# A change to a kernel

A Trainium2 kernel in raw Bass. Each change is traced through the code before it is run; then its result is given, and at the end why.

## The inputs

From the reference program:

~~~python
D_MODEL = 1024
BATCH = 1
SEQ = 512
DEPTH = 2
N_HEADS = 16
N_KV_HEADS = 2
HEAD_DIM = 64
GROUP = N_HEADS // N_KV_HEADS
ROT_DIM = HEAD_DIM // 4
ROPE_THETA = 500000.0
WINDOW = 128
BLOCK = 128
CONV_CH = D_MODEL // 2
CONV_WIDTH = 31
D_FF = -(-(8 * D_MODEL) // (3 * 256)) * 256
EPS = 1e-6
Q_W = N_HEADS * HEAD_DIM
KV_W = N_KV_HEADS * HEAD_DIM
IN_W = Q_W + 2 * KV_W + 2 * CONV_CH + 2 * D_MODEL
SPLITS = tuple(int(s) for s in np.cumsum([Q_W, KV_W, KV_W, CONV_CH, CONV_CH, D_MODEL])[:])
DEPTH_2 = 1
EXPAND = 2
D_MIX = EXPAND * D_MODEL
D_SSD = D_MIX // 2
D_SB = D_MIX - D_SSD
N_SSD_HEADS = D_SSD // HEAD_DIM
N_SB_HEADS = D_SB // HEAD_DIM
SSD_GROUPS = 2
SSD_STATE = 128
CONV_WIDTH_2 = 4
D_CONV = D_SSD + 2 * SSD_GROUPS * SSD_STATE
SSD_CHUNK = 128
SB_BLOCK = 128
D_FF_2 = -(-8 * D_MODEL // (3 * 256)) * 256
N_MOD = 6
IN_SPLITS = [int(s) for s in np.cumsum([D_SSD, D_CONV, N_SSD_HEADS, D_SB, D_SB])]
D_IN_PROJ = IN_SPLITS[-1] + D_SB
def setup_inputs(seed=0):
    out = dict(first_inputs(seed))
    for name, value in second_inputs(seed + 1).items():
        if name != "x":
            out[name + "_2"] = value
    return out
def setup_inputs(seed=0):
    import zlib
    import numpy as np
    out = dict(_drawn_inputs(seed))
    spreads = {}
    factors = {'norm_mix': 4.391,
     'q_norm': 8.0,
     'k_norm': 8.0,
     'sinks': 8.0,
     'conv_b': 2.93,
     'conv_ln_g': 5.027,
     'conv_ln_b': 5.571,
     'norm_ffn': 2.827,
     'b_ada_2': 5.878,
     'norm1_w_2': 8.0,
     'conv_b_2': 64.0,
     'd_skip_2': 200.0,
     'ssd_norm_w_2': 173.07,
     'q_norm_w_2': 80.627,
     'k_norm_w_2': 86.918,
     'norm2_w_2': 22.727}
    for name, (base, spread) in spreads.items():
        noise = np.random.default_rng([zlib.crc32(name.encode()), seed]).standard_normal(out[name].shape)
        drawn = base * np.exp(spread * noise) if base else spread * noise
        out[name] = __import__('jax').numpy.asarray(drawn.astype(out[name].dtype))
    for name, factor in factors.items():
        out[name] = (out[name] * factor).astype(out[name].dtype)
    return out
~~~

## The kernel

This version passes the check below. Parts that the changes do not touch are left out, as marked.

~~~python
import concourse.bass as bass
from concourse import mybir
from contextlib import ExitStack
F32, F32R, BF16 = mybir.dt.float32, mybir.dt.float32r, mybir.dt.bfloat16
ACT, ALU = mybir.ActivationFunctionType, mybir.AluOpType
AX = mybir.AxisListType
P, T, D = 128, 512, 1024
KT = D // P
BLK = T // P
DEPTH = 2
HD, NH = 64, 16
FT = 22
CT, TAPS = 4, 31
# ... lines 14 to 21 left out
def columns(spec):
    at, out = 0, {}
# ... lines 24 to 27 left out
LAYER_PARAMS, LAYER_COLS = columns([("norm_mix", KT), ("norm_ffn", KT), ("qk_gain", 9), ("sink", NH),
                                    ("conv_w", CT * TAPS), ("conv_b", CT), ("ln_g", CT), ("ln_b", CT)])
XT = 12
MIX_PARAMS, MIX_COLS = columns([("c", KT), ("b_ada", 48), ("norm1", KT), ("norm2", KT), ("conv_w", XT * 4),
# ... lines 32 to 34 left out
CONSTS, N_CONSTS = columns([("ident", P), ("ones", P), ("halves", 64), ("later", P), ("keep", P), ("swap", P),
                            ("cos", T), ("sin", T)])
def build(nc, x_t, stream, ada, params, consts, masks, spreads, out_t):
    ctx = ExitStack()
    with ctx:
        def sb(name, shape, dt=F32, on=ctx):
            return on.enter_context(nc.sbuf_tensor(name, shape, dt))
        def stage(name):
            return ctx.enter_context(nc.semaphore(name))
        x = sb("x", [P, KT, T])
        with ExitStack() as region:
            sb("above_ada", [P, 3, D], F32, region)
            ada_w, ada_acc = sb("ada_w", [P, 2, D], F32, region), sb("ada_acc", [P, 3, D], F32, region)
        hh, hl = sb("hh", [P, KT, T], F32R), sb("hl", [P, KT, T], F32R)
        raw = sb("raw", [P, RR, D])
        wh, wl = sb("wh", [P, RW, D], F32R), sb("wl", [P, RW, D], F32R)
        tmp = sb("tmp", [P, 6, T])
# ... lines 52 to 54 left out
        rstd, root = sb("rstd", [P, T]), sb("root", [P, T])
        rstd_q, rstd_k = root[0:NH, :], rstd[0:NH, :]
        cond = sb("cond", [P, KT])
# ... lines 58 to 64 stand in the diff
        touched = row_max[:, 1, 0:1]
        den, sink_exp, rden = sb("den", [P, 2, 4]), sb("sink_exp", [P, 2, 4]), sb("rden", [P, 2, 4])
        with ExitStack() as region:
            q = sb("q", [P, KT, T], F32, region)
            th = sb("th", [P, 2, KT, T], F32, region)
            prob = sb("prob", [P, 2, 4, 2 * P], F32, region)
            prob_t = sb("prob_t", [P, 2, 4, P], F32, region)
            k = sb("k", [P, T], F32, region)
            v_t, v = sb("v_t", [P, T], F32, region), sb("v", [P, BLK, P], F32, region)
            glu = sb("glu", [P, CT, T + TAPS - 1], F32, region)
# ... lines 75 to 77 left out
        with ExitStack() as region:
            mh, ml = sb("mh", [P, KT, T], F32R, region), sb("ml", [P, KT, T], F32R, region)
            sb("pad_gate_a", [P, KT, T], F32, region)
            ch, cl = sb("ch", [P, CT, T], F32R, region), sb("cl", [P, CT, T], F32R, region)
        with ExitStack() as region:
            ah, al = sb("ah", [P, FT * T], F32R, region), sb("al", [P, FT * T], F32R, region)
        with ExitStack() as region:
            xc = sb("xc", [P, XT, T], F32, region)
            xg = sb("xg", [P, BLK, D], F32, region)
            z = sb("z", [P, KT, T], F32, region)
            cb = sb("cb", [P, 2, T], F32, region)
            carried = sb("carried", [P, 3, D], F32, region)
            with ExitStack() as before_heads:
# ... lines 91 to 100 stand in the diff
            with ExitStack() as early:
                spread2 = sb("spread2", [NH, 8, P], F32, early)
            sp1 = sb("sp1", [P, 2048], F32, region)
            sl_ = sb("ssd_l", [P, KT, T], F32R, region)
            q2, k2 = sb("q2", [P, KT, T], F32, region), sb("k2", [P, KT, T], F32, region)
            v2 = sb("v2", [P, BLK, D], F32, region)
            ls1 = sb("ls1", [P, 1280], F32, region)
        bank = ctx.enter_context(nc.psum_tensor("bank", [P, 8, T], F32))
        flat = bank[:, :, :].rearrange("p a t -> p (a t)")
        tmp_flat = tmp[:, :, :].rearrange("p a t -> p (a t)")
        SB_AT, SB_ALL = {0: 0, 1: 512, 3: 896, 2: 1024}, 1280
# ... lines 112 to 127 left out
        lin_free = stage("lin_free")
# ... lines 129 to 141 left out
        xn_ready = stage("xn_ready")
        xc_conv, xc_ready = stage("xc_conv"), stage("xc_ready")
        dt_log, neg_a_ready, dt_ready, dt_turned, dt_acs_ready = (stage(n) for n in ("dt_log", "neg_a_ready", "dt_ready", "dt_turned", "dt_acs_ready"))
# ... lines 145 to 151 stand in the diff
            stage(n) for n in ("logit_ready", "score_out", "abs_ready", "log1p_ready", "soft_ready", "cum_ready", "arg_ready", "weight_ready", "o_ready", "oh_ready", "ol_ready"))
        pool_linked, pool_conv = stage("pool_linked"), stage("pool_conv")
        mean_out, gated = stage("mean_out"), stage("gated")
# ... lines 155 to 161 left out
        def par_l(l, name, j=0, n=1):
            at = l * LAYER_COLS + LAYER_PARAMS[name][0] + j
            return par[:, at:at + n]
        def par_m(name, j=0, n=1, rows=P):
            at = DEPTH * LAYER_COLS + MIX_PARAMS[name][0] + j
            return par[0:rows, at:at + n]
        def cst_of(name):
            at, n = CONSTS[name]
            return cst[:, at:at + n]
        ident, ones, swap, halves = cst_of("ident"), cst_of("ones"), cst_of("swap"), cst_of("halves")
        cos, sin = cst_of("cos"), cst_of("sin")
        later, keep = cst_of("later"), cst_of("keep")
        SQ_MIX, SQ_QK, SQ_LN, SQ_FFN, SQ_LAYER = 0, 8, 17, 21, 29
        M_U, M_K, M_KSPREAD, M_KSWAP, M_V, M_VT, M_CO, M_GU, M_LAYER = 0, 8, 12, 15, 26, 28, 29, 37, 81
# ... lines 176 to 178 left out
        ROOTS = 5
        KSUM, QSUM = 4, 16
        CB, MB, SB, RB = C_BLOCK2, DEPTH * M_LAYER, DEPTH * SQ_LAYER, ROOTS * DEPTH
        M_XBC, M_DT, M_Z, M_SQ, M_OUT = 0, 12, 13, 21, 37
        S_NORM1, S_SSD, S_HEADS, S_NORM2 = 0, 8, 16, 32
# ... lines 184 to 188 left out
        def ssd_tile_done(h):
            done = SSD_FIRST + SSD_STEP * (h + 1) // KT
            return done - 1 if done > SSD_FIRST + SSD_STEP * h // KT else None
# ... lines 192 to 197 stand in the diff
        block = ctx.enter_context(nc.Block())
        @block.sync
        def _(sp):
# ... lines 201 to 220 left out
        def _(pool):
            def rest(c, slot, raw_slot):
                pool.wait_ge(hi_ready, c + 1)
                nc.gpsimd.tensor_tensor(wl[:, slot, :], raw[:, raw_slot, :], wh[:, slot, :].bitcast(F32),
                                        ALU.subtract).then_inc(lo_ready, 1)
# ... lines 226 to 237 left out
            def tap(l, j):
# ... lines 239 to 246 left out
                if j == TAPS - 1:
                    pool.wait_ge(pool_linked, added)
                    nc.gpsimd.tensor_scalar(acc, acc, 0.5, par_l(l, "conv_b"), ALU.mult, ALU.add).then_inc(pool_conv, 1)
# ... lines 250 to 265 left out
        def _(act):
            links = [0]
            def link(instruction):
                links[0] += 1
                instruction.then_inc(act_linked, 1)
                act.wait_ge(act_linked, links[0])
# ... lines 272 to 282 left out
            def square(item, src):
                if item >= 2:
                    act.wait_ge(sq_used, item - 1)
                af(tmp[:, item % 2, :], src, ACT.Square).then_inc(sq_ready, 1)
            def root_of(item, dst, src, mean):
                act.wait_ge(sq_used, item)
                af(dst, src, ACT.Sqrt, bias=eps[0:src.shape[0], :], scale=mean).then_inc(root_ready, 1)
            def root_of_sum(n):
                act.wait_ge(sum_ready, n)
                if n <= N1:
                    af(root[:, :], bank[:, 4, :], ACT.Sqrt, bias=eps[:, :], scale=1.0 / D).then_inc(root_ready, 1)
                else:
                    af(rms[:, :], bank[:, 4, 0:BLK], ACT.Sqrt, bias=eps[:, :], scale=1.0 / D).then_inc(root_ready, 1)
# ... lines 296 to 299 left out
            af(cond[:, :], par_m("c", 0, KT), ACT.Silu).then_inc(cond_ready, 1)
            round_chunk(0, False)
            for l in range(DEPTH):
# ... lines 303 to 342 left out
                def exps(g):
# ... lines 344 to 349 left out
                    for i in range(4):
                        kv, at = i // 2, n * NH + 2 * (2 * j + i % 2) + i // 2
# ... lines 352 to 354 left out
                    af(sink_exp[:, g % 2, :], sink_arg[:, g % 2, :], ACT.Exp).then_inc(exp_ready, 1)
                exps(0)
                for g in range(16):
                    n, j = group(g)
                    if g == 14:
                        act.wait_ge(ln_summed, l + 1)
                        af(root[:, :], bank[:, 6, :], ACT.Sqrt, bias=eps[:, :], scale=1.0 / (CT * P)).then_inc(root_ready, 1)
# ... lines 362 to 398 left out
                with act.Fori(0, FT // 2) as i:
                    for p in range(2):
# ... lines 401 to 405 left out
                        af(ah[:, bass.ts(i * 2 + p, T)], tmp[:, 4 + p, :], ACT.Copy).then_inc(ah_ready, 1)
# ... lines 407 to 433 left out
            link(af(touched[:, :], eps[:, :], ACT.Sqrt))
            for t in range(KT):
                act.wait_ge(x_new, XN - 8 + t + 1)
                square(SB + S_NORM1 + t, x[:, t, :])
# ... lines 438 to 444 stand in the diff
                act.wait_ge(xc_conv, i + 1)
                af(xc[:, i, :], xc[:, i, :], ACT.Silu, bias=par_m("conv_b", i)).then_inc(xc_ready, 1)
            round_chunk(CB + B_DT + RW)
            act.wait_ge(lin_free, MB + M_DT + 1)
            link(af(acs_t[:, :], dt_t[:, :], ACT.Abs))
            link(af(acs_t[:, :], acs_t[:, :], ACT.Exp, scale=-1.0))
            af(acs_t[:, :], acs_t[:, :], ACT.Ln, bias=1.0).then_inc(dt_log, 1)
            for t in range(KT):
                act.wait_ge(used, CB + B_Z + t + 1)
                round_chunk(CB + B_Z + t + RW)
                if t == 3:
# ... lines 456 to 458 left out
                    af(to_end[:, :, :], to_end[:, :, :], ACT.Exp).then_inc(end_exp, 1)
# ... lines 460 to 462 left out
                if t == 0:
                    act.wait_ge(lin_free, MB + M_Z)
                af(z[:, t, :], bank[:, (MB + M_Z + t) % 4, :], ACT.Silu).then_inc(lin_free, 1)
            def copy_v(t):
                act.wait_ge(used, CB + B_V + t + 1)
                if t >= 2:
                    act.wait_ge(v2_turned, t - 1)
                af(v_tmp[t % 2][:, :], bank[:, 6, :], ACT.Copy).then_inc(v2_copied, 1)
                round_chunk(CB + B_V + t + RW)
# ... lines 472 to 493 stand in the diff
            put_v(KT - 1)
            root_of(SB + S_SSD + 4, root[:, :], bank[:, 4, :], 1.0 / (D // 2))
            act.wait_ge(rstd_ready, RB + 2)
            root_of(SB + S_SSD + 8, root[:, :], bank[:, 5, :], 1.0 / (D // 2))
# ... lines 498 to 501 left out
            for i in range(16):
                act.wait_ge(used, CB + B_Q + i + 1)
                round_chunk(CB + B_Q + i + RW)
                act.wait_ge(lin_free, MB + M_SQ + i + 1)
# ... lines 506 to 512 left out
            def weights(h):
                act.wait_ge(arg_ready, h + 1)
                af(soft[h % 2], soft[h % 2], ACT.Exp).then_inc(weight_ready, 1)
# ... lines 516 to 541 left out
            with act.Fori(0, FT // 2) as i:
                for p in range(2):
# ... lines 544 to 548 left out
                    af(ah[:, bass.ts(i * 2 + p, T)], tmp[:, 4 + p, :], ACT.Copy).then_inc(ah_ready, 1)
# ... lines 550 to 554 left out
        def _(dve):
            links = [0]
            tt, ts, stt = nc.vector.tensor_tensor, nc.vector.tensor_scalar, nc.vector.scalar_tensor_tensor
            roots = [0]
            def link(instruction):
                links[0] += 1
                instruction.then_inc(dve_linked, 1)
                dve.wait_ge(dve_linked, links[0])
            def invert(dst, src):
                roots[0] += 1
                dve.wait_ge(root_ready, roots[0])
                nc.vector.reciprocal(dst, src).then_inc(rstd_ready, 1)
                dve.wait_ge(rstd_ready, roots[0])
            def add_square(item, t):
# ... lines 569 to 571 left out
                if t == 1:
                    tt(root[:, :], tmp[:, item % 2, :], tmp[:, 1 - item % 2, :], ALU.add).then_inc(sq_used, 2)
                else:
                    dve.wait_ge(sq_used, item + t)
                    tt(root[:, :], root[:, :], tmp[:, (item + t) % 2, :], ALU.add).then_inc(sq_used, 1)
            nc.vector.memset(eps[:, :], EPS).then_inc(eps_ready, 1)
            dve.wait_ge(params_in, 16)
            for l in range(DEPTH):
                c0, m0 = l * C_LAYER, l * M_LAYER
                def gained_rest(nu, t, gain):
                    dve.wait_ge(hh_ready, 8 * nu + t + 1)
                    stt(hl[:, t, :], x[:, t, :], gain, hh[:, t, :].bitcast(F32), ALU.mult, ALU.subtract).then_inc(hl_ready, 1)
# ... lines 584 to 587 left out
                def modulation():
                    dve.wait_ge(mod_sum, l + 1)
                    tt(mod[:, 24 * l:24 * l + 24], bank[:, 0, 0:24], par_m("b_ada", 24 * l, 24), ALU.add).then_inc(mod_ready, 1)
                if l == 0:
# ... lines 592 to 596 left out
                    nc.vector.tensor_copy(ident_bf[:, :], ident).then_inc(consts_ready, 1)
# ... lines 598 to 704 left out
                for g in range(16):
# ... lines 706 to 724 left out
                    if g == 12:
# ... lines 726 to 729 left out
                        tt(tmp[:, 5, :], tmp[:, 4, :], tmp[:, 5, :], ALU.add).then_inc(conv_summed, 1)
                    if g == 13:
# ... lines 732 to 734 left out
                        tt(tmp[:, 0, :], tmp[:, 0, :], tmp[:, 4, :], ALU.add).then_inc(sq_used, CT)
# ... lines 736 to 738 left out
                for t in range(CT):
                    dve.wait_ge(ch_ready, CT * l + t + 1)
                    tt(cl[:, t, :], conv[:, t, :], ch[:, t, :].bitcast(F32), ALU.subtract).then_inc(cl_ready, 1)
                dve.wait_ge(pv_out, 16 * l + 16)
                def merged_rest(m):
                    dve.wait_ge(mh_ready, KT * l + m + 1)
                    stt(ml[:, m, :], tmp[:, 4 + m % 2, :], 0.5, mh[:, m, :].bitcast(F32), ALU.mult, ALU.subtract).then_inc(ml_ready, 1)
                for m in range(KT):
# ... lines 747 to 750 left out
                    stt(tmp[:, 2 + s, :], th[:, 0, m, :], 1.0, bank[:, (M_CO + m) % 4, :], ALU.add, ALU.mult).then_inc(lin_free, 1)
# ... lines 752 to 755 left out
                    tt(tmp[:, 4 + s, :], tmp[:, 2 + s, :], q[:, m, :], ALU.add).then_inc(merged, 1)
                merged_rest(KT - 1)
                for t in range(KT):
                    dve.wait_ge(used, c0 + C_WO + t + 1)
                    tt(x[:, t, :], x[:, t, :], bank[:, t % 4, :], ALU.add).then_inc(x_new, 1)
# ... lines 761 to 767 left out
                with dve.Fori(0, FT // 2) as i:
                    for p in range(2):
# ... lines 770 to 780 left out
                        tt(al[:, bass.ts(i * 2 + p, T)], tmp[:, 4 + p, :], ah[:, bass.ts(i * 2 + p, T)].bitcast(F32), ALU.subtract).then_inc(al_ready, 1)
                dve.wait_ge(cond_ready, 1)
                for a in range(24):
# ... lines 784 to 786 left out
                    if kk:
                        stt(acc, w, c_k, acc, ALU.mult, ALU.add).then_inc(ada_used, 1)
                    else:
                        ts(acc, w, c_k, None, ALU.mult).then_inc(ada_used, 1)
                    dve.wait_ge(ada_used, 24 * l + a + 1)
                for t in range(KT):
# ... lines 793 to 796 left out
                    tt(x[:, t, :], x[:, t, :], bank[:, t, :], ALU.add).then_inc(x_new, 1)
# ... lines 798 to 807 left out
            def scaled_tiles(nu, shift, half):
                n = nu - N1
                link(stt(mod_gain[:, n, :], mod[:, shift + 8:shift + 16], 1.0, par_m(half, 0, KT), ALU.add, ALU.mult))
                ts(q_gain[:, :], par_m("q_gain"), HD ** -0.5, None, ALU.mult).then_inc(mod_ready, 1)
# ... lines 812 to 819 left out
                for t in range(KT):
# ... lines 821 to 823 left out
                    tt(hl[:, t, :], tmp[:, 4 + t % 2, :], hh[:, t, :].bitcast(F32), ALU.subtract).then_inc(hl_ready, 1)
            dve.wait_ge(mod_ready, 2)
            scaled_tiles(N1, 0, "norm1")
            link(nc.vector.memset(pre[:, :, 0:3], 0.0))
            for i in range(XT):
                s = i % 2
                dve.wait_ge(used, CB + B_XBC + i + 1)
                nc.vector.tensor_copy(pre[:, s, 3:], bank[:, (MB + M_XBC + i) % 4, :]).then_inc(lin_free, 1)
                dve.wait_ge(lin_free, MB + M_XBC + i + 1)
                link(ts(xc[:, i, :], pre[:, s, 0:T], par_m("conv_w", 4 * i), None, ALU.mult))
                for j in range(1, 4):
                    last = stt(xc[:, i, :], pre[:, s, j:j + T], par_m("conv_w", 4 * i + j), xc[:, i, :], ALU.mult, ALU.add)
                    if j < 3:
# ... lines 837 to 851 stand in the diff
            dve.wait_ge(dt_acs_ready, 1)
            dt_n, acs_n = dt_acs[:, 0, :, :], dt_acs[:, 1, :, :]
            dve.wait_ge(end_ready, 1)
            tt(to_end[:, :, :].rearrange("p a b -> p (a b)"), bank[:, 5, 0:BLK * NH], acs_n.rearrange("p a b -> p (a b)"), ALU.subtract).then_inc(end_diff, 1)
            for g in range(2):
                dve.wait_ge(cb_ready, g + 1)
                tt(cb[:, g, :].rearrange("p (a b) -> p a b", a=BLK), bank[:, 6, :].rearrange("p (a b) -> p a b", a=BLK) if g == 0 else bank[:, 7, :].rearrange("p (a b) -> p a b", a=BLK),
                                 keep.unsqueeze(1).to_broadcast([P, BLK, P]), ALU.mult).then_inc(cb_out, 1)
            for u in range(8):
                b, hf = u // 2, u % 2
                dve.wait_ge(xs_turned, u + 1)
                tt(xg[:, b, hf * T:hf * T + T].rearrange("p (a b) -> p a b", b=HD),
                                   bank[:, 4 + u % 4, :].rearrange("p (a b) -> p a b", b=HD),
                                   dt_n[:, b, 8 * hf:8 * hf + 8].unsqueeze(2).to_broadcast([P, 8, HD]), ALU.mult).then_inc(xg_ready, 1)
# ... lines 866 to 869 left out
            for b in range(3):
                if b:
                    dve.wait_ge(state_ready, b)
                tt(heads_of(xd[:, :]), heads_of(xg[:, b, :]), per_head(to_end[:, b, :]), ALU.mult).then_inc(xd_ready, 1)
                dve.wait_ge(state_ready, b + 1)
                st = bank[:, 4 + 2 * (b % 2):6 + 2 * (b % 2), :].rearrange("p a b -> p (a b)")
                if b == 0:
                    nc.vector.tensor_copy(carried[:, 0, :], st).then_inc(state_out, 1)
                else:
                    dve.wait_ge(state_out, b)
# ... lines 880 to 909 stand in the diff
            invert(rstd[:, :], root[:, :])
            invert(tmp[:, 2, :], root[:, :])
            for t in range(KT):
                stt(z[:, t, :], z[:, t, :], par_m("ssd_norm", t), rstd[:, :] if t < 4 else tmp[:, 2, :], ALU.mult, ALU.mult).then_inc(y_normed, 1)
            for t in range(KT):
                dve.wait_ge(ssdh_ready, t + 1)
                tt(sl_[:, t, :], z[:, t, :], sh_[:, t, :].bitcast(F32), ALU.subtract).then_inc(ssdl_ready, 1)
            def norm_head(i):
                dst, gain = (q2[:, i, :], q_gain[:, :]) if i < 8 else (k2[:, i - 8, :], par_m("k_gain"))
                dve.wait_ge(rb2_ready, i + 1)
                stt(dst, dst, gain, bank[:, 4 + i % 2, :], ALU.mult, ALU.mult).then_inc(qk2_normed, 1)
            dve.wait_ge(lin_free, MB + M_SQ)
            dve.wait_ge(ssdl_ready, KT)
            for i in range(16):
                dve.wait_ge(used, CB + B_Q + i + 1)
                nc.vector.tensor_copy(q2[:, i, :] if i < 8 else k2[:, i - 8, :], bank[:, (MB + M_SQ + i) % 4, :]).then_inc(lin_free, 1)
# ... lines 926 to 930 left out
            def add_ssd(t):
                dve.wait_ge(used, CB + B_WO + t + 1)
                stt(x[:, t, :], bank[:, 6, :], mod[:, 16 + t:17 + t], x[:, t, :], ALU.mult, ALU.add).then_inc(ssd_added, 1)
# ... lines 934 to 944 left out
            def suffixes(h):
# ... lines 946 to 948 left out
                tt(later_soft[:, P:2 * P], s1[:, 2 * P:3 * P], later_soft[:, 2 * P:3 * P], ALU.add).then_inc(suffix_ready, 1)
            def argument(h):
                dve.wait_ge(cum_ready, h + 1)
                tt(soft[h % 2], score[h % 2], flat[:, 3 * T:3 * T + SB_ALL], ALU.subtract).then_inc(arg_ready, 1)
            def heads_out(t):
                dve.wait_ge(oh_ready, t + 1)
                tt(hl[:, t, :], bank[:, 7, :], hh[:, t, :].bitcast(F32), ALU.subtract).then_inc(ol_ready, 1)
            take_scores(0)
            absolute(0)
            for h in range(NH):
# ... lines 959 to 968 left out
                stt(soft[h % 2], score[h % 2], 0.0, log1p, ALU.max, ALU.add).then_inc(soft_ready, 1)
# ... lines 970 to 979 left out
            for t in range(KT):
                dve.wait_ge(used, CB + B_WO + KT + t + 1)
                stt(x[:, t, :], bank[:, (MB + M_OUT + t) % 4, :], mod[:, 16 + t:17 + t], x[:, t, :], ALU.mult, ALU.add).then_inc(x_new, 1)
# ... lines 983 to 987 left out
            with dve.Fori(0, FT // 2) as i:
                for p in range(2):
# ... lines 990 to 994 left out
                    tt(al[:, bass.ts(i * 2 + p, T)], tmp[:, 4 + p, :], ah[:, bass.ts(i * 2 + p, T)].bitcast(F32), ALU.subtract).then_inc(al_ready, 1)
            for t in range(KT):
# ... lines 997 to 1000 left out
                stt(x[:, t, :], bank[:, t, :], mod[:, 40 + t:41 + t], x[:, t, :], ALU.mult, ALU.add).then_inc(x_new, 1)
        @block.tensor
        def _(pe):
            mm = nc.tensor.matmul
# ... lines 1005 to 1015 left out
            def sum_squares(item, dst, weights, start, stop):
                pe.wait_ge(sq_ready, item + 1)
                mm(dst, weights, tmp[:, item % 2, :], start=start, stop=stop).then_inc(sq_used, 1)
            def sum_of_squares(last_item):
                pe.wait_ge(sq_used, last_item + 1)
                mm(bank[:, 4, :], ones, root[:, :], start=True, stop=True).then_inc(sum_ready, 1)
# ... lines 1022 to 1042 left out
            for l in range(DEPTH):
# ... lines 1044 to 1054 left out
                def head_sums(i):
# ... lines 1056 to 1058 left out
                    for n in range(BLK):
                        at = KSUM + 2 * n if i == 0 else QSUM + n * NH + 2 * (i - 1)
# ... lines 1061 to 1101 left out
                def scores(g):
# ... lines 1103 to 1115 left out
                    for i in range(2):
                        c = i * 2 * P
                        for kv in range(2):
                            half = slice(HD * kv, HD * kv + HD)
# ... lines 1120 to 1126 left out
                for g in range(16):
# ... lines 1128 to 1130 left out
                    if g == 13:
                        pe.wait_ge(conv_summed, l + 1)
                        pe.wait_ge(gate_free, 16 * l + g + EARLY_GATES)
                        mm(bank[:, 6, :], ones, tmp[:, 5, :], start=True, stop=True).then_inc(mean_ready, 1)
                    if g == 14:
                        pe.wait_ge(sq_used, s0 + SQ_LN + CT)
                        pe.wait_ge(gate_free, 16 * l + 16)
                        mm(bank[:, 6, :], ones, tmp[:, LN_TMP[0], :], start=True, stop=True).then_inc(ln_summed, 1)
# ... lines 1139 to 1154 left out
                    for w in range(1 if n == 0 else 0, 2):
                        for kv in range(2):
                            half = slice(HD * kv, HD * kv + HD)
# ... lines 1158 to 1213 left out
            pe.wait_ge(sq_used, SB + S_NORM1 + KT)
# ... lines 1215 to 1219 left out
            for i in range(XT + 1):
                lin(CB + B_XBC + i, MB + i, (lambda kk: pe.wait_ge(hl_ready, 8 * N1 + kk + 1)) if i == 0 else lambda kk: None)
# ... lines 1222 to 1228 left out
            def states(b):
# ... lines 1230 to 1234 left out
                for g in range(2):
                    last = mm(bank[:, 4 + 2 * (b % 2) + g, :], bn[:, g, b, :], xd[:, g * T:g * T + T], start=True, stop=True)
                last.then_inc(state_ready, 1)
            for t in range(KT):
# ... lines 1239 to 1245 stand in the diff
                    pe.wait_ge(xc_ready, XT)
                    for g in range(2):
                        for b in range(BLK):
                            at = slice(b * P, b * P + P)
                            last = mm(bank[:, 6 + g, at], xc[:, 8 + g, at], xc[:, 10 + g, at], start=True, stop=True)
                        last.then_inc(cb_ready, 1)
                if t == 2:
                    pe.wait_ge(dt_acs_ready, 1)
                    pe.wait_ge(mod_ready, 2)
                    mm(bank[:, 5, 0:BLK * NH], ident[:, P - 1:P].to_broadcast([P, P]),
# ... lines 1256 to 1268 left out
                    for u in range(4, 8):
                        turn_xs(u)
                if t in (6, 7):
# ... lines 1272 to 1284 stand in the diff
                pe.wait_ge(v2_copied, t + 1)
                if t:
                    pe.wait_ge(v2_out, t)
                for b in range(BLK):
                    last = turn(bank[:, 7, b * P:b * P + P], v_tmp[t % 2][:, b * P:b * P + P], ident)
                last.then_inc(v2_turned, 1)
            def half_v(h):
                t = h // 2
                c = CB + B_V + t
                if h % 2 == 0:
                    pe.wait_ge(lo_ready, c + 1)
                    if t:
                        pe.wait_ge(v2_copied, t)
                    else:
                        pe.wait_ge(state_out, 2)
                for kk in range((h % 2) * 4, (h % 2) * 4 + 4):
# ... lines 1301 to 1327 stand in the diff
                if i in (0, 8):
                    pe.wait_ge(rstd_ready, RB + 4 + i // 8)
                    pe.wait_ge(spread2_in, 16)
                if i >= 2:
                    pe.wait_ge(qk2_normed, i - 1)
                mm(bank[:, 4 + i % 2, :], spread2[:, i % 8, :], rstd_q if i < 8 else rstd_k, start=True, stop=True).then_inc(rb2_ready, 1)
            def head_squares(i):
                j = i % 8
                if i == 8:
                    pe.wait_ge(v2_out, KT)
                sum_squares(SB + S_HEADS + i, bank[0:NH, 6 + i // 8, :], halves[:, 30 - 2 * j:46 - 2 * j], j == 0, j == 7)
# ... lines 1339 to 1345 stand in the diff
                c = CB + B_Q + i
                tile(c, c % RW, (MB + M_SQ + i) % 4, hh, hl)
                for j in SQUARES_AFTER.get(i, [i - 1]):
# ... lines 1349 to 1371 left out
            def logits(h):
                t, half = h // 2, slice((h % 2) * HD, (h % 2) * HD + HD)
                if h == 0:
                    pe.wait_ge(qk2_normed, 16)
                    pe.wait_ge(lin_free, MB + M_OUT)
                else:
                    pe.wait_ge(score_out, h)
                for j in range(BLK):
                    at, n = SB_AT[j], T - j * P
# ... lines 1381 to 1383 left out
            def later_sums(h):
# ... lines 1385 to 1389 left out
                for j in (2, 3, 1, 0):
                    at, n = 3 * T + SB_AT[j], T - j * P
                    src = soft[h % 2][:, SB_AT[j]:SB_AT[j] + n]
# ... lines 1393 to 1402 left out
            def values(h):
                t, half = h // 2, slice((h % 2) * HD, (h % 2) * HD + HD)
# ... lines 1405 to 1431 left out
            pe.wait_ge(sq_used, SB + S_NORM2 + KT)
# ... lines 1433 to 1451 left out
def arrange(inputs):
# ... lines 1453 to 1460 left out
        return np.stack([a, b], axis=1).reshape(-1, P, D)
# ... lines 1462 to 1464 left out
    for l in range(DEPTH):
        w = f["w_in"][l]
        at = np.cumsum([0, NH * HD, P, P, CT * P, CT * P, D, D])
        wq, wk, wv, wu, wug, wga, wgb = (w[:, a:b] for a, b in zip(at[:-1], at[1:]))
        co = tiles(f["w_conv_out"][l][:, pairs]).reshape(4, 2, P, CT * P).transpose(0, 2, 1, 3).reshape(4, P, D)
        gu = f["w_gate_up"][l]
        chunks += [weave(tiles(wug), tiles(wu)), tiles(wk), tiles(wq[:, pairs]), tiles(wv), tiles(wga[:, pairs]), tiles(wgb[:, pairs]),
                   co, tiles(f["w_out"][l][pairs]), weave(tiles(gu[:, :FT * P]), tiles(gu[:, FT * P:])),
                   f["w_down"][l].reshape(FT, P, D)]
        two = lambda g: np.concatenate([g, g])[:, None]
        cols += [col(f["norm_mix"][l]), col(f["norm_ffn"][l]), two(f["k_norm"][l]), np.repeat(two(f["q_norm"][l]), 8, axis=1),
                 np.broadcast_to(f["sinks"][l][None], (P, NH)),
                 f["conv_w"][l].reshape(TAPS, CT, P).transpose(2, 1, 0).reshape(P, CT * TAPS),
                 col(f["conv_b"][l]), col(f["conv_ln_g"][l]), col(f["conv_ln_b"][l])]
# ... lines 1479 to 1489 stand in the diff
             two(f["q_norm_w_2"][0]), two(f["k_norm_w_2"][0])]
    stream = np.concatenate(chunks)
    par = np.concatenate(cols, axis=1)
    i = np.arange(P)
    cst = np.zeros((P, N_CONSTS), np.float32)
# ... lines 1495 to 1497 left out
    put("ident", np.eye(P))
    put("ones", 1.0)
# ... lines 1500 to 1524 left out
    row, tile_, at = np.arange(32)[:, None, None], np.arange(16)[None, :, None], i[None, None, :]
# ... lines 1526 to 1536 left out
        args.append(nc.dram_tensor(name, a.shape, mybir.dt.from_np(a.dtype), kind="ExternalInput").ap())
# ... lines 1538 to 1542 left out
~~~

## The check

Each version is built for the chip and then run in the instruction-level simulator with its race detector on. The run must end, and the outputs must be finite and agree with the reference within bounds. A version can fail by a data race, a semaphore race, a deadlock, NaN or inf, wrong values, a read of memory that it has not written, or a refusal by the build. The simulator fills memory that was never written with NaN and refuses most reads of bytes that still belong to an earlier tile.

## Change 1, to the kernel above

~~~diff
--- before.py
+++ after.py
@@ -58,7 +58,7 @@
         mod = sb("mod", [P, 48])
         mod_gain = sb("mod_gain", [P, 2, KT])
         small = sb("small", [P, 3])
-        eps, q_gain, neg_a = small[:, 0:1], small[:, 1:2], small[0:NH, 2:3]
+        eps, q_gain, neg_a = small[:, 0:1], small[:, 1:2], small[:, 2:3]
         neg_sink = sb("neg_sink", [P, NH])
         row_max, neg_max, sink_arg = sb("row_max", [P, 2, 4]), sb("neg_max", [P, 2, 4]), sb("sink_arg", [P, 2, 4])
         rms = row_max[:, 0, :]
@@ -91,10 +91,10 @@
                 bn = sb("bn", [P, 2, BLK, P], F32, before_heads)
                 xd = sb("xd", [P, D], F32, before_heads)
                 pre = sb("pre", [P, 2, T + 3], F32, before_heads)
-                dt_t = sb("dt_t", [NH, T], F32, before_heads)
+                dt_t = sb("dt_t", [P, T], F32, before_heads)
                 to_end, whole = sb("to_end", [P, BLK, NH], F32, before_heads), sb("whole", [P, BLK, NH], F32, before_heads)
             sb("under_v2", [P, BLK, D], F32, region)
-            acs_t = sb("acs_t", [NH, T], F32, region)
+            acs_t = sb("acs_t", [P, T], F32, region)
             dt_acs = sb("dt_acs", [P, 2, BLK, NH], F32, region)
         with ExitStack() as region:
             sh_ = sb("ssd_h", [P, KT, T], F32R, region)
@@ -145,7 +145,8 @@
         end_ready, end_diff, end_exp = stage("end_ready"), stage("end_diff"), stage("end_exp")
         cb_ready, cb_out, bn_turned, bn_out = (stage(n) for n in ("cb_ready", "cb_out", "bn_turned", "bn_out"))
         xs_turned, xg_ready, xd_ready, state_ready, state_out = (stage(n) for n in ("xs_turned", "xg_ready", "xd_ready", "state_ready", "state_out"))
-        run_ready, run_diff, run_exp, decayed, y_ready, y_out = (stage(n) for n in ("run_ready", "run_diff", "run_exp", "decayed", "y_ready", "y_out"))
+        run_ready, run_diff, run_exp, diff_exp = (stage(n) for n in ("run_ready", "run_diff", "run_exp", "diff_exp"))
+        within_ready, across_ready, y_ready, y_out = (stage(n) for n in ("within_ready", "across_ready", "y_ready", "y_out"))
         y_normed, ssdh_ready, ssdl_ready = (stage(n) for n in ("y_normed", "ssdh_ready", "ssdl_ready"))
         spread2_in, rb2_ready, qk2_normed, v2_turned, v2_out = (stage(n) for n in ("spread2_in", "rb2_ready", "qk2_normed", "v2_turned", "v2_out"))
         logit_ready, score_out, abs_ready, log1p_ready, soft_ready, cum_ready, arg_ready, weight_ready, o_ready, oh_ready, ol_ready = (
@@ -192,6 +193,8 @@
         def ssd_early(h):
             return SSD_STEP * h % KT == KT - 1
         v_tmp = [root, rstd]
+        within = [[tmp[:, 2, :], tmp[:, 3, :]], [cos, sin]]
+        across = [tmp[:, 4, :], tmp[:, 5, :]]
         SQUARES_AFTER = {0: [], 1: [], 2: [], 3: [0], 4: [1, 2], 5: [3, 4]}
         def group(g):
             return g // 4, g % 4
@@ -438,7 +441,7 @@
             root_of_sum(N1 + 1)
             act.wait_ge(mod_ready, 3)
             scaled_tiles(N1, 0)
-            af(neg_a[:, :], par_m("a_log", rows=NH), ACT.Exp).then_inc(neg_a_ready, 1)
+            af(neg_a[:, :], par_m("a_log"), ACT.Exp).then_inc(neg_a_ready, 1)
             for i in range(XT):
                 act.wait_ge(used, CB + B_XBC + i + 1)
                 round_chunk(CB + B_XBC + i + RW)
@@ -472,22 +475,21 @@
             def put_v(t):
                 act.wait_ge(v2_turned, t + 1)
                 af(v2[:, :, t * P:t * P + P], bank[:, 7, :].rearrange("p (a b) -> p a b", a=BLK), ACT.Copy).then_inc(v2_out, 1)
-            for h in range(NH):
-                s = h % 2
-                act.wait_ge(run_ready, h + 1)
-                if h >= 2:
-                    act.wait_ge(y_ready, h - 1)
-                af(tmp[:, 4 + s, :], bank[:, s, :], ACT.Exp).then_inc(run_exp, 1)
-                act.wait_ge(run_diff, h + 1)
-                af(tmp[:, 2 + s, :], tmp[:, 2 + s, :], ACT.Exp).then_inc(run_exp, 1)
-                if h % 2 == 0 and h:
-                    copy_v(h // 2 - 1)
-                if h % 2 and h >= 3:
-                    if h == 3:
+            for t in range(KT):
+                for e in range(2):
+                    act.wait_ge(run_diff, 2 * t + e + 1)
+                    af(within[t % 2][e], within[t % 2][e], ACT.Exp).then_inc(diff_exp, 1)
+                if t:
+                    copy_v(t - 1)
+                    act.wait_ge(y_ready, t)
+                for e in range(2):
+                    af(across[e], bank[:, e, :], ACT.Exp).then_inc(run_exp, 1)
+                if t:
+                    if t == 1:
                         act.wait_ge(state_out, 3)
-                    put_v(h // 2 - 1)
-                    act.wait_ge(y_out, h // 2)
-                    square(SB + S_SSD + h // 2 - 1, z[:, h // 2 - 1, :])
+                    put_v(t - 1)
+                    act.wait_ge(y_out, t)
+                    square(SB + S_SSD + t - 1, z[:, t - 1, :])
             copy_v(KT - 1)
             act.wait_ge(y_out, KT)
             square(SB + S_SSD + KT - 1, z[:, KT - 1, :])
@@ -837,15 +839,15 @@
                         link(last)
                 last.then_inc(xc_conv, 1)
             dve.wait_ge(used, CB + B_DT + 1)
-            ts(dt_t[:, :], bank[0:NH, (MB + M_DT) % 4, :], par_m("dt_bias", rows=NH), None, ALU.add).then_inc(lin_free, 1)
+            ts(dt_t[:, :], bank[:, (MB + M_DT) % 4, :], par_m("dt_bias"), None, ALU.add).then_inc(lin_free, 1)
             dve.wait_ge(dt_log, 1)
             dve.wait_ge(lin_free, MB + M_DT + 1)
             link(stt(dt_t[:, :], dt_t[:, :], 0.0, acs_t[:, :], ALU.max, ALU.add))
             dve.wait_ge(neg_a_ready, 1)
             link(ts(neg_a[:, :], neg_a[:, :], -1.0, None, ALU.mult))
-            link(ts(tmp[0:NH, 2, :], dt_t[:, :], neg_a[:, :], None, ALU.mult))
+            link(ts(tmp[:, 2, :], dt_t[:, :], neg_a[:, :], None, ALU.mult))
             for b in range(BLK):
-                last = nc.vector.tensor_tensor_scan(acs_t[:, b * P:b * P + P], ones[0:NH, :], tmp[0:NH, 2, b * P:b * P + P], 0.0, ALU.mult, ALU.add)
+                last = nc.vector.tensor_tensor_scan(acs_t[:, b * P:b * P + P], ones, tmp[:, 2, b * P:b * P + P], 0.0, ALU.mult, ALU.add)
             last.then_inc(dt_ready, 1)
             dve.wait_ge(dt_turned, 1)
             nc.vector.tensor_copy(dt_acs[:, :, :, :].rearrange("p a b c -> p (a b c)"), bank[:, 4, 0:2 * BLK * NH]).then_inc(dt_acs_ready, 1)
@@ -880,30 +882,32 @@
                     link(tt(heads_of(carried[:, b, :]), heads_of(carried[:, b - 1, :]), per_head(whole[:, b, :]), ALU.mult))
                     tt(carried[:, b, :], carried[:, b, :], st, ALU.add).then_inc(state_out, 1)
             blocks_of = lambda ap: ap.rearrange("p (a b) -> p a b", a=BLK)
-            def run_differences(h):
-                s = h % 2
-                dve.wait_ge(run_ready, h + 1)
-                if h >= 2:
-                    dve.wait_ge(y_ready, h - 1)
-                dve.wait_ge(run_exp, 2 * h + 1)
-                link(tt(blocks_of(tmp[:, 2 + s, :]), blocks_of(bank[:, s, :]), acs_n[:, :, h].unsqueeze(2).to_broadcast([P, BLK, P]), ALU.subtract))
-                ts(tmp[:, 2 + s, :], tmp[:, 2 + s, :], 0.0, None, ALU.min).then_inc(run_diff, 1)
+            def run_differences(t):
+                dve.wait_ge(run_ready, t + 1)
+                if t >= 2:
+                    dve.wait_ge(y_ready, t - 1)
+                for e in range(2):
+                    h, dst = 2 * t + e, within[t % 2][e]
+                    link(tt(blocks_of(dst), blocks_of(bank[:, e, :]), acs_n[:, :, h].unsqueeze(2).to_broadcast([P, BLK, P]), ALU.subtract))
+                    ts(dst, dst, 0.0, None, ALU.min).then_inc(run_diff, 1)
             def finish_y(t):
-                dve.wait_ge(y_ready, 2 * t + 2)
+                dve.wait_ge(y_ready, t + 1)
                 link(stt(xc[:, t, :], xc[:, t, :], par_m("d_skip", t), bank[:, 2 + t % 2, :], ALU.mult, ALU.add))
                 tt(z[:, t, :], z[:, t, :], xc[:, t, :], ALU.mult).then_inc(y_out, 1)
             run_differences(0)
             dve.wait_ge(cb_out, 2)
-            for h in range(NH):
-                s, g = h % 2, h // 8
-                if h + 1 < NH:
-                    run_differences(h + 1)
-                dve.wait_ge(run_exp, 2 * h + 1)
-                tt(tmp[:, 4 + s, :], tmp[:, 4 + s, :], xc[:, 10 + g, :], ALU.mult).then_inc(decayed, 1)
-                dve.wait_ge(run_exp, 2 * h + 2)
-                tt(tmp[:, 2 + s, :], tmp[:, 2 + s, :], cb[:, g, :], ALU.mult).then_inc(decayed, 1)
-                if h % 2 == 0 and h:
-                    finish_y(h // 2 - 1)
+            for t in range(KT):
+                g = t // 4
+                for e in range(2):
+                    dve.wait_ge(diff_exp, 2 * t + e + 1)
+                    tt(within[t % 2][e], within[t % 2][e], cb[:, g, :], ALU.mult).then_inc(within_ready, 1)
+                for e in range(2):
+                    dve.wait_ge(run_exp, 2 * t + e + 1)
+                    tt(across[e], across[e], xc[:, 10 + g, :], ALU.mult).then_inc(across_ready, 1)
+                if t:
+                    finish_y(t - 1)
+                if t + 1 < KT:
+                    run_differences(t + 1)
             finish_y(KT - 1)
             dve.wait_ge(y_out, KT)
             dve.wait_ge(v2_turned, KT)
@@ -1239,7 +1243,7 @@
                 if t == 1:
                     pe.wait_ge(dt_ready, 1)
                     pe.wait_ge(root_ready, RB + 1)
-                    for w, src in enumerate((dt_t, acs_t)):
+                    for w, src in enumerate((dt_t[0:NH, :], acs_t[0:NH, :])):
                         for b in range(BLK):
                             last = turn(bank[:, 4, (w * BLK + b) * NH:(w * BLK + b + 1) * NH], src[:, b * P:b * P + P], ident[0:NH, 0:NH])
                     last.then_inc(dt_turned, 1)
@@ -1272,13 +1276,17 @@
                     states(t - 6)
                 lin(CB + B_Z + t, MB + M_Z + t)
             states(2)
-            def running(h):
-                if h == 0:
+            head_rows = [slice(0, NH), slice(HD, HD + NH)]
+            def running(t):
+                if t == 0:
                     pe.wait_ge(lin_free, MB + M_SQ)
-                if h >= 2:
-                    pe.wait_ge(run_diff, h - 1)
-                    pe.wait_ge(run_exp, 2 * h - 3)
-                mm(bank[:, h % 2, :], ident[0:NH, h:h + 1].to_broadcast([NH, P]), acs_t[:, :], start=True, stop=True).then_inc(run_ready, 1)
+                else:
+                    pe.wait_ge(run_diff, 2 * t)
+                    pe.wait_ge(run_exp, 2 * t)
+                for e, rows in enumerate(head_rows):
+                    at = rows.start + 2 * t + e
+                    last = mm(bank[:, e, :], ident[rows, at:at + 1].to_broadcast([NH, P]), acs_t[rows, :], start=True, stop=True)
+                last.then_inc(run_ready, 1)
             def sum_y(t):
                 sum_squares(SB + S_SSD + t, bank[:, 4 + t // 4, :], ones, t % 4 == 0, t % 4 == 3)
             def turn_v(t):
@@ -1301,27 +1309,33 @@
                     last = three(bank[:, 6, :], c % RW, kk, hh[:, kk, :], hl[:, kk, :], kk == 0, kk == KT - 1)
                 if h % 2:
                     last.then_inc(used, 1)
+            halves_of = [slice(0, HD), slice(HD, P)]
             running(0)
-            for h in range(NH):
-                t, s, half = h // 2, h % 2, slice((h % 2) * HD, (h % 2) * HD + HD)
-                if h + 1 < NH:
-                    running(h + 1)
-                half_v(h)
-                if s == 0 and t:
-                    turn_v(t - 1)
-                pe.wait_ge(decayed, 2 * h + 2)
-                if h == 0:
+            for t in range(KT):
+                half_v(2 * t)
+                if t + 1 < KT:
+                    running(t + 1)
+                half_v(2 * t + 1)
+                if t == 0:
                     pe.wait_ge(state_out, 3)
-                if t >= 2 and s == 0:
+                if t >= 2:
                     pe.wait_ge(y_out, t - 1)
+                pe.wait_ge(within_ready, 2 * t + 2)
                 for b in range(BLK):
                     at = slice(b * P, b * P + P)
-                    last = mm(bank[half, 2 + t % 2, at], xg[:, b, h * HD:h * HD + HD], tmp[:, 2 + s, at], start=True, stop=b == 0)
-                    if b:
-                        last = mm(bank[half, 2 + t % 2, at], carried[:, b - 1, h * HD:h * HD + HD], tmp[:, 4 + s, at], start=False, stop=True)
+                    for e, half in enumerate(halves_of):
+                        mm(bank[half, 2 + t % 2, at], xg[:, b, t * P + e * HD:t * P + e * HD + HD], within[t % 2][e][:, at],
+                           start=b == 0, stop=b == 0, skip_group_check=True)
+                pe.wait_ge(across_ready, 2 * t + 2)
+                for b in range(1, BLK):
+                    at = slice(b * P, b * P + P)
+                    for e, half in enumerate(halves_of):
+                        last = mm(bank[half, 2 + t % 2, at], carried[:, b - 1, t * P + e * HD:t * P + e * HD + HD], across[e][:, at],
+                                  start=False, stop=True, skip_group_check=True)
                 last.then_inc(y_ready, 1)
-                if s == 1 and t:
+                if t:
                     sum_y(t - 1)
+                    turn_v(t - 1)
             sum_y(KT - 1)
             turn_v(KT - 1)
             def spread_heads(i):
@@ -1339,7 +1353,7 @@
             for i in range(16):
                 if i < 4:
                     pe.wait_ge(y_out, KT)
-                    pe.wait_ge(run_exp, 2 * NH)
+                    pe.wait_ge(run_exp, NH)
                     pe.wait_ge(lin_free, MB + M_SQ)
                 else:
                     pe.wait_ge(lin_free, MB + M_SQ + i - 3)
@@ -1479,11 +1493,11 @@
     w = f["w_in_2"][0]
     at = np.cumsum([0, D, XT * P, NH, D, D, D])
     wz, wxbc, wdt, wq, wk, wv = (w[:, a:b] for a, b in zip(at[:-1], at[1:]))
-    wdt = np.concatenate([wdt, np.zeros((D, P - NH), w.dtype)], axis=1)
+    wdt = np.concatenate([wdt, np.zeros((D, HD - NH), w.dtype)] * 2, axis=1)
     wo = f["w_out_2"][0].reshape(2, KT, P, KT, P).transpose(0, 3, 2, 1, 4).reshape(16, P, D)
     chunks += [tiles(wxbc), tiles(wdt), tiles(wz), tiles(wv), tiles(wq), tiles(wk), wo,
                weave(tiles(f["w_gate_2"][0]), tiles(f["w_up_2"][0])), f["w_down_2"][0].reshape(FT, P, D)]
-    few = lambda v: np.concatenate([v, np.zeros(P - NH, v.dtype)])[:, None]
+    few = lambda v: np.concatenate([v, np.zeros(HD - NH, v.dtype)] * 2)[:, None]
     cols += [col(f["c_2"][0]), col(f["b_ada_2"][0]), col(f["norm1_w_2"][0]), col(f["norm2_w_2"][0]),
              f["conv_w_2"][0].reshape(4, XT, P).transpose(2, 1, 0).reshape(P, XT * 4), col(f["conv_b_2"][0]),
              few(f["dt_bias_2"][0]), few(f["a_log_2"][0]), col(np.repeat(f["d_skip_2"][0], HD)), col(f["ssd_norm_w_2"][0]),
~~~

### Trace

1. The hunks in order.
 - `neg_a` becomes `small[:, 2:3]`; `dt_t` and `acs_t` become [P, T].
 - Semaphore `decayed` goes; `diff_exp`, `within_ready`, `across_ready` come.
 - `within` is tmp 2, 3 or `cos`, `sin`; `across` is tmp 4, 5.
 - ACT: `neg_a` exp over 128 rows; the 16-head loop becomes 8 pair trips with `copy_v`, `put_v` and `square` moved.
 - DVE: the dt chain runs on 128 rows; `run_differences`, the multiplies and `finish_y` go by pair.
 - PE: the dt turn slices rows 0:16; `running` uses rows 0:16 and 64:80 into banks 0 and 1; y matmuls write banks 2 and 3; `sum_y` and `turn_v` move; the later wait becomes `run_exp` NH.
 - Host: `wdt` and `few` put a second copy at 64.

2. Host widths: `[wdt, zeros(48)] * 2` gives 16+48+16+48 = 128 columns, and `few` gives 128 rows. Heads therefore sit at rows 0–15 and 64–79. Padding rows have dt = log 2 and neg_a = -1, so a scan of 128 steps reaches about -89, which is finite. `par_m("dt_bias")` and `par_m("a_log")` are [P, 1], and `ones` is [P, P], matching the scan's 128 elements.

3. SBUF space: a tensor with fewer partitions already reserves its bytes on all 128, so `dt_t` and `acs_t` stay at 2048 bytes per partition. Does `v2` overwrite `dt_t`? It overlays it, as before; `put_v(0)` comes after `state_out` 3, and PE's turn of `dt_t` preceded `dt_turned`, which DVE waited on before producing those states. The added rows have the same writers and are covered by that chain.

4. `running(t)`: for t=0, e=1, `at` = 64+0+1 = 65, and `ident[64:80, 65]` selects row 65, head 1. For t=3, e=0, `at` = 6; for t=7, e=1, it is 79, head 15. The operands both start at partition 64, a legal row-tile position. The two row tiles write different banks, 0 and 1, so the warning about different row tiles in one bank does not bite.

5. Banks 0 and 1 between DVE and ACT: does ACT read them while DVE does? ACT reads them only after `run_diff` 2t+2, when both DVE subtractions are finished. DVE reads again after `run_ready` t+2, and `running(t+1)` waits `run_exp` 2t+2. The banks alternate cleanly.

6. `within` reuse: at t=2, DVE rewrites tmp 2 after `y_ready` 1, so PE's t=0 matmuls are complete. At t=3 it rewrites `cos` after `y_ready` 2. The first overwrite of `cos` is in the mixer, where no printed line reads `cos` or `sin` as rotation tables. The readers inside the two layers are in left-out lines. `across` at trip t is written after `y_ready` t, which covers PE's reads in trip t-1.

7. Accumulation: for b=0 each half issues `start=True`. The Trainium skill's PSUM page says this clears bits over the bank in the quadrants written; half 0 touches quadrants 0–1 and half 1 quadrants 2–3. Later blocks with `start=False` find clear bits and overwrite, then the carried products add. For b=0 there is no carried term. `last` is the final matmul in PE order, and matmuls complete in that order, so `y_ready` covers the group.

8. First trip by hand. PE: `running(0)`, `half_v(0)`; DVE: `run_diff` 1, 2; ACT: `diff_exp` 1, 2, then `run_exp` 1, 2; DVE: `within_ready` 1, 2 and `across_ready` 1, 2. PE passes `running(1)` on `run_diff` 2 and `run_exp` 2, ends `half_v(1)`, then issues y for t=0, giving `y_ready` 1. DVE computes the differences for t=1, `run_diff` 3, 4. Nothing blocks.

9. Second trip, t=1. ACT: `diff_exp` 3, 4; `copy_v(0)` passes because `half_v(1)` raised `used`; `y_ready` 1 is met; `run_exp` 3, 4. PE: `half_v(2)` waits `v2_copied` 1, met; `running(2)` waits `run_diff` 4 and `run_exp` 4, met; `half_v(3)`; `within_ready` 4 and `across_ready` 4 are met by DVE; `y_ready` reaches 2. Up to here both queues move.

10. What follows on PE at t=1 is `sum_y(t - 1)` and then `turn_v(t - 1)`. `sum_y(0)` is `sum_squares(SB + S_SSD, ...)`, whose first line is `pe.wait_ge(sq_ready, item + 1)`, i.e. SB+9. Who raises it? Norm1's squares are items SB+0 to SB+7, reaching SB+8. The ninth is ACT's `square(SB + S_SSD + t - 1, z[:, t - 1, :])` at t=1.

11. Does ACT reach that square? Its order at t=1 is `act.wait_ge(state_out, 3)`, `put_v(0)`, `act.wait_ge(y_out, 1)`, `square(SB+8)`. `put_v(0)` begins with `act.wait_ge(v2_turned, 1)`. `v2_turned` is raised only by `turn_v`, and `turn_v(0)` stands behind `sum_y(0)` on PE. So PE waits for ACT's square, and ACT waits for PE's turn: a closed cycle.

12. Could another increment open it? In the removed code, `turn_v(t - 1)` was issued at s == 0 and `sum_y(t - 1)` at s == 1, so the turn came first, matching ACT's put-then-square. No printed line raises `sq_ready` beyond the item numbers there. At the tail, ACT squares tile 7 before `put_v(KT - 1)`, agreeing with `sum_y(KT - 1)` then `turn_v(KT - 1)`; only the in-loop order is reversed.

13. Remaining counts: `run_exp` totals 2·8 = 16 = NH, matching the final wait. `finish_y(0)` needs `y_ready` 1, and DVE can finish it, but that frees neither waiting engine. DVE proceeds to its t=2 work and then blocks too, since ACT never issues the third pair of exps.

14. Weighing: operand shapes, partition starts, bank alternation and accumulation all close. The cycle between `sq_ready` SB+9 and `v2_turned` 1 depends on program order alone and is met at t=1 on every schedule. No earlier certain fault was found. The forecast is a deadlock between PE and ACT.

Verdict before the run: it deadlocks (chance of passing: 3 in 100).

### Result

The version deadlocked.

~~~text
DeadlockException: Deadlock detected!
simulate(): machine quiescent with 25 timeline(s) still parked — deadlock:
  core 0 I-10634: parked on SemWait { wait: SyncWait { sync_type: semaphore, id: 115, ant_name: Some("sq_ready"), wait_mode: sem_ge_imm, wait_value: Some(67), wait_reg: None }, receive_overhead_ns: 29 }
  core 0 I-12785: parked on SemWait { wait: SyncWait { sync_type: semaphore, id: 111, ant_name: Some("lo_ready"), wait_mode: sem_ge_reg, wait_value: None, wait_reg: Some("SP_tmp_65") }, receive_overhead_ns: 0 }
  core 0 I-2206: parked on SemWait { wait: SyncWait { sync_type: semaphore, id: 198, ant_name: Some("v2_turned"), wait_mode: sem_ge_imm, wait_value: Some(1), wait_reg: None }, receive_overhead_ns: 8 }
  core 0 I-476: parked on SemWait { wait: SyncWait { sync_type: semaphore, id: 110, ant_name: Some("hi_ready"), wait_mode: sem_ge_reg, wait_value: None, wait_reg: Some("Pool_tmp_473") }, receive_overhead_ns: 35 }
[cut]
~~~

## Trying a fix

Steps 10 and 11 found this fault. With SB = 58, `sq_ready` 67 is SB + 9, PE's wait in `sum_y(0)`; `v2_turned` 1 is ACT's wait in `put_v(0)`. The `lo_ready` and `hi_ready` waits belong to SP and Pool, which feed chunks.

~~~diff
--- before.py
+++ after.py
@@ -1335,6 +1335,6 @@
                 last.then_inc(y_ready, 1)
                 if t:
+                    turn_v(t - 1)
                     sum_y(t - 1)
-                    turn_v(t - 1)
             sum_y(KT - 1)
             turn_v(KT - 1)
~~~

In trip t, `turn_v(t - 1)` needs only `v2_copied` t and `v2_out` t - 1, both already reachable. It releases `put_v(t - 1)`; `y_ready` t releases `finish_y(t - 1)`, so ACT reaches the square that `sum_y(t - 1)` awaits. Bank 7 and the `v_tmp` buffers keep their waits, and no count or space changes. The remaining risk is a race hidden so far, above all over `cos` and `sin`, whose earlier readers are not printed. Chance of passing: 88 in 100.

The patched version passed the check.

The run confirms that turning before summing lets the program end with race-free, agreeing results; the patched version was not run on a chip. The patch cures the fault and adds no wait. It gives up no part of the change, though the turn still stands behind the y matmuls of its trip, where the removed code issued it ahead of them. The tail already agrees with ACT and needs no mending. The forecast's worry over `cos` and `sin` rested on left-out lines; the simulator reported no race there.

## Why change 1 failed

The rule comes from the code: each engine runs its waits in program order, so two waits that each stand ahead of the increment the other needs never open. Before the change, PE called `turn_v(t - 1)` at `s == 0` and `sum_y(t - 1)` at `s == 1`, the order of ACT's `put_v` and `square`.

A chip would hang too (not run): the Trainium skill's hang guide names an unsatisfiable set of semaphore waits as a cause.

The trace in hindsight. The verdict of a deadlock was right, and steps 10 and 11 decided it. Step 12 compared the order with the removed code and the tail, which pointed to the repair. It considered only printed lines for other increments of `sq_ready`, and step 6 left the layers' use of `cos` and `sin` to left-out lines. The failing run settles the first doubt, since the awaited increment never arrived. The patched version keeps the shared `cos` and `sin` buffers and the two-row-tile matmuls, so its pass supports those closures in the simulator only.

To carry over. When a loop is restructured and calls on one engine are reordered, list the waits and increments of each call against the order of every engine that it waits for or releases, from the first trip in which the calls run.
